# A change to a kernel

A Trainium2 kernel in Tile. Each change is traced through the code before it is run; then its result is given, and at the end why.

## The inputs

From the reference program:

~~~python
D_MODEL = 1024
BATCH = 1
SEQ = 256
DEPTH = 2
CHUNK = 64
D_MIX = D_MODEL
CONV_GROUPS = 8
CONV_GROUP_DIM = 64
W_CONV = CONV_GROUPS * CONV_GROUP_DIM
CONV_K = 3
LRU_HEADS = 8
LRU_HEAD_DIM = 64
W_LRU = LRU_HEADS * LRU_HEAD_DIM
LRU_CONV_K = 4
RG_C = 8.0
D_IN_TOT = 3 * W_CONV + 2 * W_LRU
D_FF = 3584
N_EXPERTS = 8
TOP_K = 2
N_DENSE = (DEPTH + 1) // 2
N_MOE = DEPTH // 2
EPS = 1e-6
kernel_name = "hybrid_shortconv_rglru_moe_trunk"
_drawn_inputs = setup_inputs
def setup_inputs(seed: int = 0) -> dict:
    key = jax.random.key(seed)
    ks = jax.random.split(key, 24)
    f32 = jnp.float32
    nrm = lambda k, shape, fan_in: jax.random.normal(k, shape, f32) * (fan_in ** -0.5)
    u = jax.random.uniform(ks[11], (DEPTH, W_LRU), f32, minval=0.9, maxval=0.999)
    a0 = u ** (1.0 / RG_C)
    lam = jnp.log(a0) - jnp.log1p(-a0)
    return {
        "x": jax.random.normal(ks[0], (BATCH, SEQ, D_MODEL), f32),
        "norm_mix": 1.0 + 0.02 * jax.random.normal(ks[1], (DEPTH, D_MODEL), f32),
        "norm_ffn": 1.0 + 0.02 * jax.random.normal(ks[2], (DEPTH, D_MODEL), f32),
        "norm_final": 1.0 + 0.02 * jax.random.normal(ks[3], (D_MODEL,), f32),
        "w_in": nrm(ks[4], (DEPTH, D_MODEL, D_IN_TOT), D_MODEL),
        "conv_w": nrm(ks[5], (DEPTH, CONV_K, W_CONV), CONV_K),
        "lru_conv_w": nrm(ks[6], (DEPTH, LRU_CONV_K, W_LRU), LRU_CONV_K),
        "lru_conv_b": 0.02 * jax.random.normal(ks[7], (DEPTH, W_LRU), f32),
        "lru_wa": nrm(ks[8], (DEPTH, LRU_HEADS, LRU_HEAD_DIM, LRU_HEAD_DIM), LRU_HEAD_DIM),
        "lru_ba": 0.02 * jax.random.normal(ks[9], (DEPTH, W_LRU), f32),
        "lru_wx": nrm(ks[10], (DEPTH, LRU_HEADS, LRU_HEAD_DIM, LRU_HEAD_DIM), LRU_HEAD_DIM),
        "lru_bx": 0.02 * jax.random.normal(ks[12], (DEPTH, W_LRU), f32),
        "lru_lambda": lam,
        "w_out": nrm(ks[13], (DEPTH, D_MIX, D_MODEL), D_MIX),
        "ffn_w_gate": nrm(ks[14], (N_DENSE, D_MODEL, D_FF), D_MODEL),
        "ffn_w_up": nrm(ks[15], (N_DENSE, D_MODEL, D_FF), D_MODEL),
        "ffn_w_down": nrm(ks[16], (N_DENSE, D_FF, D_MODEL), D_FF),
        "w_router": nrm(ks[17], (N_MOE, D_MODEL, N_EXPERTS), D_MODEL),
        "moe_w_gate": nrm(ks[18], (N_MOE, N_EXPERTS, D_MODEL, D_FF), D_MODEL),
        "moe_w_up": nrm(ks[19], (N_MOE, N_EXPERTS, D_MODEL, D_FF), D_MODEL),
        "moe_w_down": nrm(ks[20], (N_MOE, N_EXPERTS, D_FF, D_MODEL), D_FF),
    }
def setup_inputs(seed=0):
    import zlib
    import numpy as np
    out = dict(_drawn_inputs(seed))
    spreads = {}
    factors = {'norm_final': 8.996, 'lru_ba': 26.99, 'lru_bx': 8.0}
    for name, (base, spread) in spreads.items():
        noise = np.random.default_rng([zlib.crc32(name.encode()), seed]).standard_normal(out[name].shape)
        drawn = base * np.exp(spread * noise) if base else spread * noise
        out[name] = __import__('jax').numpy.asarray(drawn.astype(out[name].dtype))
    for name, factor in factors.items():
        out[name] = (out[name] * factor).astype(out[name].dtype)
    return out
~~~

## The kernel

This version passes the check below. Parts that the changes do not touch are left out, as marked.

~~~python
from contextlib import ExitStack
import concourse.bass as bass
import concourse.tile as tile
from concourse import mybir
from concourse._compat import with_exitstack
F32 = mybir.dt.float32
F16 = mybir.dt.float16
I32 = mybir.dt.int32
AF = mybir.ActivationFunctionType
OP = mybir.AluOpType
PSUM = bass.MemoryType.PSUM
P = 128
T = 256
D = 1024
KD = D // P
NE = 8
NG = 14
CAP = 80
EPS = 1e-6
SX = 16.0
SY = 4.0
SW = 256.0
IN_SCALE = 1.0 / (SX * SW)
OUT_SCALE = 1.0 / (SY * SW)
RAW = 11
SPLIT = 9
MOE = 28 + 3 * NG
SPARE = (("gw", "ig"), ("a", "th"), ("cs", "r"))
LEAD = (7.0, 3.0)
FIRST_SPARE = MOE + 9 + RAW
_SMALL = {}
_n = 0
for _name, _w in (("nm", 16), ("nf", 16), ("nl", 8), ("cw", 24), ("lw", 32), ("lb", 8), ("ba", 8),
                  ("bx", 8), ("lam", 8), ("wr", 64)):
    _SMALL[_name] = (_n, _n + _w)
    _n += _w
NSMALL = _n
NORMS = 40
@with_exitstack
def trunk(ctx: ExitStack, tc: tile.TileContext, x, w, small, gates, last, out):
    nc = tc.nc
    V, S, PE, G = nc.vector, nc.scalar, nc.tensor, nc.gpsimd
    const = ctx.enter_context(tc.tile_pool(name="const", bufs=1))
    rawp = ctx.enter_context(tc.tile_pool(name="rawp", bufs=RAW))
    spl = ctx.enter_context(tc.tile_pool(name="spl", bufs=SPLIT))
    wk = ctx.enter_context(tc.tile_pool(name="wk", bufs=1))
    pp = ctx.enter_context(tc.tile_pool(name="pp", bufs=4, space=PSUM))
    def t4(n, shape=(P, 4, T), dt=F32, **kw):
        return wk.tile(list(shape), dt, name=n, tag=n, **kw)
    def mm(shape=(P, 2, T), dt=F32):
        return pp.tile(list(shape), dt, name="mm", tag="mm", bufs=4)
    def acc(shape=(P, 2, T), dt=F32):
        return pp.tile(list(shape), dt, name="acc", tag="acc", bufs=4)
    xT = t4("xT", (P, KD, T))
    for k in range(0, KD, 2):
        nc.sync.dma_start(xT[:, k:k + 2], x[:, k:k + 2])
    sm = const.tile([P, NSMALL], F32, name="sm")
    nc.sync.dma_start(sm[:, :NORMS], small[:, :NORMS])
    par = {n: sm[:, a:b] for n, (a, b) in _SMALL.items()}
    raw, parts = {}, {}
    state = {"loaded": 0, "split": 0, "experts": False}
    NT = w.shape[0]
    def load(upto):
        while state["loaded"] < min(upto, NT, NT if state["experts"] else FIRST_SPARE):
            i = state["loaded"]
            at = i - FIRST_SPARE
            if 0 <= at < len(SPARE):
                raw[i] = [(slice(j * 1024, (j + 1) * 1024), t4(n, (P, 1024))) for j, n in enumerate(SPARE[at])]
            else:
                t = rawp.tile([P, 2048], F32, name="raw")
                raw[i] = [(sl, t[:, sl]) for sl in pieces(i)]
            for sl, t in raw[i]:
                nc.sync.dma_start(t, w[i][:, sl])
            state["loaded"] += 1
    def pieces(i):
        n = 2 if i in (0, NT - 2, NT - 1) else 1
        return [slice(j * 2048 // n, (j + 1) * 2048 // n) for j in range(n)]
    def split_pieces(r, t, step=2048):
        for sl, src in r:
            n = sl.stop - sl.start
            for k in range(0, n, step):
                to = slice(sl.start + k, sl.start + min(k + step, n))
                yield t[:, 0, to], t[:, 1, to], src[:, k:min(k + step, n)]
    def heads(r, t, step=2048):
        for hi, _, src in split_pieces(r, t, step):
            S.activation(hi, src, AF.Copy, scale=SW)
    def tails(r, t, step=2048):
        for hi, lo, src in split_pieces(r, t, step):
            V.scalar_tensor_tensor(lo, src, SW, hi, op0=OP.mult, op1=OP.subtract)
    def split_tile(i, r):
        t = spl.tile([P, 2, 2048], F16, name="hl")
        for piece in split_pieces(r, t):
            hi, lo, src = piece
            S.activation(hi, src, AF.Copy, scale=SW)
            V.scalar_tensor_tensor(lo, src, SW, hi, op0=OP.mult, op1=OP.subtract)
        parts[i] = [t[:, 0], t[:, 1]]
    def whole(i):
        return i >= MOE and (i - MOE) % 6 == 5
    def split(upto):
        while state["split"] < min(upto, NT):
            i = state["split"]
            load(i + 1)
            if whole(i):
                parts[i] = [t[:, k:k + D] for _, t in raw.pop(i) for k in range(0, t.shape[1], D)]
            else:
                split_tile(i, raw.pop(i))
            state["split"] += 1
            load(i + 1 + RAW)
    def gate_weights(l):
        t = t4("gw", (P, 2, 4, P))
        nc.sync.dma_start(t, gates[:, l])
        return t
    load(3)
    nc.sync.dma_start(sm[:, NORMS:], small[:, NORMS:])
    load(4)
    gw = {0: gate_weights(0)}
    load(RAW)
    jp = const.tile([P, P], I32, name="jp")
    G.iota(jp, pattern=[[1, P]], base=0, channel_multiplier=-1)
    identf = const.tile([P, P], F32, name="identf")
    V.tensor_scalar(identf, jp, 0.0, None, op0=OP.is_equal)
    onesf = const.tile([P, 1], F32, name="onesf")
    V.memset(onesf, 1.0)
    early = const.tile([P, 1], F32, name="early")
    S.activation(early, onesf, AF.Sqrt)
    nsp = const.tile([P, 8], F32, name="nsp")
    psp = const.tile([P, 8], F32, name="psp")
    lws = const.tile([P, 32], F32, name="lws")
    wrg = const.tile([P, KD, NE], F32, name="wrg")
    def constants():
        lam = par["lam"]
        lt = const.tile([P, 6, 8], F32, name="lt")
# ... lines 133 to 150 left out
    nrm = {}
    def squares(ssq, sqs):
        V.tensor_tensor(sqs[0], sqs[0], sqs[1], op=OP.add)
        V.tensor_tensor(sqs[0][:, 0:2], sqs[0][:, 0:2], sqs[0][:, 2:4], op=OP.add)
        V.tensor_tensor(ssq, sqs[0][:, 0], sqs[0][:, 1], op=OP.add)
    def rows(sqs):
        ms = acc((P, 2))
        for n, sq in enumerate(sqs):
            for c in range(2):
                PE.matmul(ms[:, c:c + 1], sq[:, c * P:(c + 1) * P], onesf, start=(n == 0 and c == 0),
                          stop=(n == len(sqs) - 1), skip_group_check=True)
        sd = wk.tile([P, 2], F32, name="sd", bufs=2)
        r = wk.tile([P, 2], F32, name="rn", bufs=2)
        V.tensor_scalar(sd, ms, 1.0 / (D * SX * SX), EPS / (SX * SX), op0=OP.mult, op1=OP.add)
        S.activation(sd, sd, AF.Sqrt)
        V.reciprocal(r, sd)
        return r, sd
    def spread(cols, o):
        for c in range(2):
            PE.transpose(o[:, c * P:(c + 1) * P], cols[:, c:c + 1].to_broadcast([P, P]), identf)
    def limited(sd):
        sdl = wk.tile([P, 2], F32, name="sdl", bufs=2)
        rl = wk.tile([P, 2], F32, name="rl", bufs=2)
        V.tensor_scalar(sdl, sd, 1.0 / (8.0 * SX), None, op0=OP.max)
        V.reciprocal(rl, sdl)
        o = mm((P, T))
        spread(rl, o)
        rs = wk.tile([P, T], F32, name="rs", bufs=2)
        S.activation(rs, o, AF.Copy)
        nrm["rs"], nrm["sdl"] = rs, sdl
    def chunk(h, k, gcol, scale):
        xs = wk.tile([P, T], F32, name="xs", bufs=2)
        V.scalar_tensor_tensor(xs, xT[:, k], gcol[:, k:k + 1], scale, op0=OP.mult, op1=OP.mult)
        S.activation(h[:, 0, k], xs, AF.Copy)
        V.tensor_tensor(h[:, 1, k], xs, h[:, 0, k], op=OP.subtract)
# ... lines 186 to 199 left out
    def residual(accs, gcol):
        sqs = [t4("uc"), t4("r")]
        h = t4("h", (P, 2, KD, T), F16)
        for d in range(KD):
            V.scalar_tensor_tensor(xT[:, d], accs[d // 2][:, d % 2], OUT_SCALE, xT[:, d], op0=OP.mult, op1=OP.add)
            chunk(h, d, gcol, nrm["rs"])
            S.activation(sqs[d // 4][:, d % 4], xT[:, d], AF.Square)
        got = {}
        def sums():
            ssq = wk.tile([P, T], F32, name="ssq")
            squares(ssq, sqs)
            r, sd = rows([ssq])
            q = wk.tile([P, 2], F32, name="q", bufs=2)
            V.scalar_tensor_tensor(q, r, IN_SCALE, nrm["sdl"], op0=OP.mult, op1=OP.mult)
            got["q"], got["sd"] = q, sd
        def finish():
            o = acc((P, T))
            spread(got["q"], o)
            nrm["rr"] = wk.tile([P, T], F32, name="rr", bufs=2)
            S.activation(nrm["rr"], o, AF.Copy)
            return got["sd"]
        return h, sums, finish
    def both(row):
        return row[:, None, :].to_broadcast([P, 2, T])
    def mm3(o, wt, cols, a_hi, a_lo, start, stop):
        PE.matmul(o, wt[0][:, cols], a_hi, start=start, stop=False, skip_group_check=True)
        PE.matmul(o, wt[0][:, cols], a_lo, start=False, stop=False, skip_group_check=True)
        PE.matmul(o, wt[1][:, cols], a_hi, start=False, stop=stop, skip_group_check=True)
    pos = {"t": 0}
    def take(n=1):
        i = pos["t"]
        pos["t"] += n
        return list(range(i, i + n))
    def proj(h, look):
        (i,) = take()
        split(i + 1)
        wt = parts.pop(i)
        o = mm()
        for k in range(KD):
            for c in range(2):
                mm3(o[:, c], wt, slice(k * 256 + c * P, k * 256 + (c + 1) * P), h[:, 0, k], h[:, 1, k],
                    start=(k == 0 and c == 0), stop=(k == KD - 1))
        split(i + 1 + look)
        return o
    def mixer(l, h, sums, finish, later):
# ... lines 245 to 254 left out
        uc = t4("uc")
# ... lines 256 to 269 left out
        ge = t4("ge")
# ... lines 271 to 278 left out
        if rr is not None:
            rr2 = wk.tile([P, T], F32, name="rr2")
            V.tensor_tensor(rr2, rr, rr, op=OP.mult)
        cs = t4("cs")
        def c_gate(s):
            o = proj(h, 2)
            sl = slice(2 * s, 2 * s + 2)
            if rr is not None:
                V.tensor_tensor(cs[:, sl], o, both(rr2), op=OP.mult)
            else:
                S.activation(cs[:, sl], o, AF.Copy, scale=IN_SCALE * IN_SCALE)
        c_gate(0)
        r, ig = t4("r"), t4("ig")
# ... lines 292 to 297 left out
        a, th = t4("a"), t4("th")
# ... lines 299 to 303 left out
        V.tensor_tensor(ig, ig, uc, op=OP.mult)
        V.scalar_tensor_tensor(th, a2, 1.0, th, op0=OP.add, op1=OP.mult)
# ... lines 306 to 308 left out
        V.tensor_tensor(th, th, ig, op=OP.mult)
        flat = lambda t: t.rearrange("p j t -> p (j t)")
        hs = t4("uc")
        V.tensor_tensor_scan(flat(hs), flat(a), flat(th), 0.0, op0=OP.mult, op1=OP.add)
        yb = wk.tile([P, 2, 4, T], F16, name="yb", tag="ge")
        yf = t4("r")
        V.scalar_tensor_tensor(yf, hs, SY, ge, op0=OP.mult, op1=OP.mult)
# ... lines 316 to 329 left out
        yc = wk.tile([P, 2, 4, T], F16, name="yc", tag="cs")
# ... lines 331 to 337 left out
        accs = [acc() for _ in range(4)]
        for n, kk in enumerate((4, 6, 0, 2)):
            (i,) = take()
            split(i + 1)
            wt = parts.pop(i)
            order = [(q, d) for q in range(2) for d in range(KD)]
            if n == 3:
                order = [(q, d) for d in range(KD) for q in range(2)]
            for q, d in order:
                y, k = (yb, kk + q - 4) if kk >= 4 else (yc, kk + q)
                mm3(accs[d // 2][:, d % 2], wt, slice(q * D + d * P, q * D + (d + 1) * P), y[:, 0, k], y[:, 1, k],
                    start=(n == 0 and q == 0 and d % 2 == 0), stop=(n == 3 and q == 1))
            split(i + 3)
        return accs
    def gate_up(ig, iu, h, n, between=None):
        if isinstance(iu, int) and iu < MOE:
            split(iu + 1)
        wts = [parts.pop(ig), parts.pop(iu)]
        if 4 * n <= 512:
            banks = [mm((P, 2, 2, n))]
            o = [[banks[0][:, a, c] for c in range(2)] for a in range(2)]
            first = {(0, 0)}
        else:
            banks = [mm((P, 2, n)) for _ in range(2)]
            o = [[banks[c][:, a] for c in range(2)] for a in range(2)]
            first = {(0, 0), (0, 1)}
        for a in range(2):
            for k in range(KD):
                for c in range(2):
                    mm3(o[a][c], wts[a], slice(k * 256 + c * P, k * 256 + (c + 1) * P), h(0, k), h(1, k),
                        start=(k == 0 and (a, c) in first), stop=(k == KD - 1))
            if a == 0 and between is not None:
                between()
        return banks
    def hidden(banks, n, hd, rr=None, tags=("ssq", "rr2")):
        for b, bank in enumerate(banks):
            if rr is not None:
                gu = wk.tile([P, 2, T], F32, name="gu", tag=("uc", "ge")[b])
                V.tensor_tensor(gu, bank, both(rr), op=OP.mult)
                bank, scale, sg, hf = gu, 1.0, gu[:, 0], gu[:, 1]
            else:
                shape = list(bank.shape[:1]) + list(bank.shape[2:])
                scale = IN_SCALE
                sg, hf = [wk.tile(shape, F32, name=f"sg{i}", tag=t) for i, t in enumerate(tags)]
            S.activation(sg, bank[:, 0], AF.Silu, scale=scale)
            if hd.dtype == F32:
                V.scalar_tensor_tensor(hd, bank[:, 1], scale * SY * SW, sg, op0=OP.mult, op1=OP.mult)
                continue
            V.scalar_tensor_tensor(hf, bank[:, 1], scale * SY, sg, op0=OP.mult, op1=OP.mult)
            sl = slice(0, 2) if len(banks) == 1 else b
            S.activation(hd[:, 0, sl], hf, AF.Copy)
            V.tensor_tensor(hd[:, 1, sl], hf, hd[:, 0, sl], op=OP.subtract)
        return hd
    def ffn(l, h, sums, finish, later):
        hh = lambda part, k: h[:, part, k]
        accs = []
        def down(g, i, hd):
            split(i + 1)
            wt = parts.pop(i)
            if g == 0:
                accs.extend(acc() for _ in range(4))
            order = [(c, d) for c in range(2) for d in range(KD)]
            if g == NG - 1:
                order = [(c, d) for d in range(KD) for c in range(2)]
            for c, d in order:
                mm3(accs[d // 2][:, d % 2], wt, slice(c * D + d * P, c * D + (d + 1) * P), hd[:, 0, c], hd[:, 1, c],
                    start=(g == 0 and c == 0 and d % 2 == 0), stop=(g == NG - 1 and c == 1))
        def space(g):
            return wk.tile([P, 2, 2, T], F16, name="hd", tag=("cs", "a", "th")[g % 3])
        waiting = []
        for g in range(NG):
            ig, iu, idn = take(3)
            banks = gate_up(ig, iu, hh, T, finish if g == 1 else None)
            split(idn + 1 + 3)
            if g == 0:
                sums()
                held = (banks, idn)
                continue
            if g == 1:
                waiting.append((0, held[1], hidden(held[0], T, space(0), nrm["rr"])))
                later()
            hd = hidden(banks, T, space(g), nrm["rr"])
            waiting.append((g, idn, hd))
            if 0 < g < NG - 1:
                down(*waiting.pop(0))
        while waiting:
            down(*waiting.pop(0))
        return accs
    def moe(l, accs, extra_load):
# ... lines 427 to 431 left out
        B = lambda n, *s, dt=F32: wk.tile([P, *s], dt, name=n)
        half = D // 2
        def yts(c, q):
            return xT[:, 4 * q + c:4 * q + c + 3:2]
        hg = wk.tile([P, 2, 2, D], F16, name="hg", tag="h")
        lg, slot, sel = B("lg", 2, NE), B("slot", 2, NE), B("sel", 2, NE, dt=F16)
        rS = B("rS", 2)
        def another(i, step):
            t = spl.tile([P, 2, 2048], F16, name="hl")
            parts[i] = [t[:, 0], t[:, 1]]
            return list(split_pieces(raw.pop(i), t, step))
        def head(piece):
            S.activation(piece[0], piece[2], AF.Copy, scale=SW)
        def tail(piece):
            V.scalar_tensor_tensor(piece[1], piece[2], SW, piece[0], op0=OP.mult, op1=OP.subtract)
        def routing():
# ... lines 448 to 451 left out
            ssq = wk.tile([P, T], F32, name="ssq")
            xg = [t4("uc"), t4("ge")]
            sqs = {}
            def residual_chunk(d):
                V.scalar_tensor_tensor(xT[:, d], accs[d // 2][:, d % 2], OUT_SCALE, xT[:, d], op0=OP.mult, op1=OP.add)
                for c in range(2):
                    PE.matmul(logit[:, c], xT[:, d, c * P:(c + 1) * P], wrg[:, d], start=(d == 0 and c == 0),
                              stop=(d == KD - 1), skip_group_check=True)
            def square(d):
                sqs[d] = ssq if d == 0 else wk.tile([P, T], F32, name="sq", tag=("xs", "rs", "rr")[d % 3], bufs=2)
                S.activation(sqs[d], xT[:, d], AF.Square)
            def add(d):
                V.tensor_tensor(ssq, ssq, sqs[d], op=OP.add)
            for p in range(4):
# ... lines 466 to 479 left out
            rk, sd = B("rk", 2, NE), wk.tile([P, 2], F32, name="sd", bufs=2)
# ... lines 481 to 498 left out
            def turn(q, c):
                tr = turned[q, c] = (acc if (q, c) == (1, 1) else mm)((P, half))
                for z in range(4):
                    PE.transpose(tr[:, z * P:(z + 1) * P], xg[q][:, z, c * P:(c + 1) * P], identf)
                S.activation(hg[:, c, 0, q * half:(q + 1) * half], tr, AF.Copy, scale=rS[:, c:c + 1])
            def rest(q, c):
                sl = slice(q * half, (q + 1) * half)
                V.scalar_tensor_tensor(hg[:, c, 1, sl], turned[q, c], rS[:, c:c + 1], hg[:, c, 0, sl], op0=OP.mult,
                                       op1=OP.subtract)
# ... lines 508 to 531 left out
        lists, got, hes = {}, {}, {}
        def gather_lists(e):
            lists[e] = wk.tile([P, 2, CAP], F16, name="oh", tag="rs", bufs=2)
            for c in range(2):
                V.tensor_scalar(lists[e][:, c], iota1, slot[:, c, e:e + 1], None, op0=OP.is_equal)
            hes[e] = wk.tile([P, KD, 2, CAP], F16, name="he", tag=("uc", "ge")[e % 2])
        def gather_products(e, q):
            o = got[e, q] = mm((P, 2, 2, CAP))
            for z in range(2):
                k = 2 * q + z
                for part in range(2):
                    for c in range(2):
                        PE.matmul(o[:, z, part], hg[:, c, part, k * P:(k + 1) * P], lists[e][:, c],
                                  start=(z == 0 and part == 0 and c == 0), stop=(c == 1), skip_group_check=True)
        def gather_parts(e, q):
            S.activation(hes[e][:, 2 * q:2 * q + 2], got.pop((e, q)), AF.Copy)
        comb = B("comb", 2, NE)
        def softmax():
            mx, ex, sv = B("mx", 2), B("ex", 2, NE), B("sv", 2)
            V.tensor_reduce(mx, lg, axis=mybir.AxisListType.X, op=OP.max)
            V.tensor_tensor(ex, lg, mx[:, :, None].to_broadcast([P, 2, NE]), op=OP.subtract)
            for c in range(2):
                V.tensor_scalar(ex[:, c], ex[:, c], rS[:, c:c + 1], 1.0 / SX, op0=OP.mult, op1=OP.mult)
            S.activation(ex, ex, AF.Exp)
            V.tensor_tensor(ex, ex, sel, op=OP.mult)
            V.tensor_reduce(sv, ex, axis=mybir.AxisListType.X, op=OP.add)
            V.reciprocal(sv, sv)
            V.tensor_scalar(sv, sv, 1.0 / SY, None, op0=OP.mult)
            V.tensor_tensor(comb, ex, sv[:, :, None].to_broadcast([P, 2, NE]), op=OP.mult)
        most, mx1, mxi, each = B("most", NE), B("mx1", 1), B("mxi", 1, dt=I32), B("each", NE, dt=I32)
        def lengths():
            total = mm((P, NE))
            for c in range(2):
                PE.matmul(total, onesq, sel[:, c], start=(c == 0), stop=(c == 1))
            V.tensor_copy(most, total)
            V.tensor_reduce(mx1, most, axis=mybir.AxisListType.X, op=OP.max)
            V.tensor_copy(mxi, mx1)
            V.tensor_copy(each, most)
        def turn_back(q):
            o = mm((P, 2, T))
            for c in range(2):
                for z in range(2):
                    PE.transpose(o[:, c, z * P:(z + 1) * P], xT[:, 2 * q + z, c * P:(c + 1) * P], identf)
            S.activation(xT[:, 2 * q:2 * q + 2], o, AF.Copy)
        sgt, back = {}, {}
        def scatter_turn(e):
            back[e] = mm((CAP, T))
            for c in range(2):
                PE.matmul(back[e][:, c * P:(c + 1) * P], lists[e][:, c], identh, start=(c == 0), stop=(c == 1),
                          skip_group_check=True)
        def scatter_copy(e):
            sgt[e] = wk.tile([CAP, T], F16, name="sgt", tag="rr", bufs=2)
            S.activation(sgt[e], back.pop(e), AF.Copy)
        steps = [(e, g) for e in range(NE) for g in range(NG)]
        eaccs = {}
        def down(e, g, i, hd):
            wt = parts.pop(i)
            if g == 0:
                eaccs[e] = [acc((CAP, half)) for _ in range(2)]
            if whole(i):
                for c in range(2):
                    for q in range(2):
                        PE.matmul(eaccs[e][q], hd[:, c], wt[c][:, q * half:(q + 1) * half], start=(g == 0 and c == 0),
                                  stop=(g == NG - 1 and c == 1), skip_group_check=True)
                return
            for c in range(2):
                for part, wpart in ((0, 0), (0, 1), (1, 0)):
                    for q in range(2):
                        PE.matmul(eaccs[e][q], hd[:, part, c], wt[wpart][:, c * D + q * half:c * D + (q + 1) * half],
                                  start=(g == 0 and c == 0 and part == 0 and wpart == 0),
                                  stop=(g == NG - 1 and c == 1 and part == 1), skip_group_check=True)
        def evacuate(e):
            ye = wk.tile([CAP, 2, D], F16, name="ye", tag="r")
            for q in range(2):
                sl = slice(q * half, (q + 1) * half)
                S.activation(ye[:, 0, sl], eaccs[e][q], AF.Copy, scale=OUT_SCALE * SY)
                V.scalar_tensor_tensor(ye[:, 1, sl], eaccs[e][q], OUT_SCALE * SY, ye[:, 0, sl], op0=OP.mult,
                                       op1=OP.subtract)
            return ye
        def combine(e, ye, c=None):
            for c in range(2) if c is None else (c,):
                for q in range(2):
                    o = mm((P, half))
                    for part in range(2):
                        PE.matmul(o, sgt[e][:, c * P:(c + 1) * P], ye[:, part, q * half:(q + 1) * half],
                                  start=(part == 0), stop=(part == 1))
                    V.scalar_tensor_tensor(yts(c, q), o.rearrange("p (n t) -> p n t", n=2), comb[:, c, e:e + 1],
                                           yts(c, q), op0=OP.mult, op1=OP.add)
        todo = {"heads": MOE + 10, "tails": MOE + 10, "n": 9}
        halves = {}
        def next_heads():
            while todo["heads"] < NT and whole(todo["heads"]):
                i = todo["heads"]
                parts[i] = [t[:, k:k + D] for _, t in raw.pop(i) for k in range(0, t.shape[1], D)]
                todo["heads"] += 1
            i = todo["heads"]
            if i == NT:
                return
            todo["heads"] += 1
            t = spl.tile([P, 2, 2048], F16, name="hl")
            halves[i] = (raw.pop(i), t)
            heads(*halves[i])
            parts[i] = [t[:, 0], t[:, 1]]
        def next_tails():
            while todo["tails"] < NT and whole(todo["tails"]):
                todo["tails"] += 1
            i = todo["tails"]
            if i == NT:
                return
            todo["tails"] += 1
            todo["n"] += 1
            tails(*halves.pop(i))
            load(i + 1 + RAW + len(SPARE))
        def groups():
            ready = None
            for n, (e, g) in enumerate(steps):
                ig, iu, idn = take(3)
                he = hes[e]
                bank = gate_up(ig, iu, lambda part, k: he[:, k, part], CAP)[0]
                if ready is not None and n > 1:
                    combine(*ready, c=(g - 1))
                    if g == 2:
                        ready = None
                if g == 4:
                    scatter_turn(e)
                if n == 1:
                    lengths()
                if e == 0 and 5 <= g < 9:
                    turn_back(g - 5)
                if 8 <= g < 12 and e + 1 < NE:
                    gather_products(e + 1, g - 8)
                if n:
                    down(*before)
                used = 2 * (n + 1) + (n + 1) // 2
                lead = LEAD[0] + (LEAD[1] - LEAD[0]) * n / (len(steps) - 1)
                k = max(1 if n == 0 else 0, used + int(lead) - todo["n"])
                sg, hf = [wk.tile([P, 2, CAP], F32, name=f"sg{j}", tag=t) for j, t in enumerate(("ssq", "rr2"))]
                hd = wk.tile([P, 2, CAP] if whole(idn) else [P, 2, 2, CAP], F32 if whole(idn) else F16, name="hdm",
                             tag="xs", bufs=2)
                for j in range(k + 2):
                    if j < k:
                        next_heads()
                    if j == 0:
                        S.activation(sg, bank[:, 0], AF.Silu, scale=IN_SCALE)
                    if j < k:
                        next_tails()
                    if j == 0:
                        V.scalar_tensor_tensor(hd if whole(idn) else hf, bank[:, 1],
                                               IN_SCALE * SY * (SW if whole(idn) else 1.0), sg, op0=OP.mult,
                                               op1=OP.mult)
                    if j == 1 and not whole(idn):
                        S.activation(hd[:, 0], hf, AF.Copy)
                        V.tensor_tensor(hd[:, 1], hf, hd[:, 0], op=OP.subtract)
                if n and before[1] == NG - 1:
                    ready = (before[0], evacuate(before[0]))
                if g == 4:
                    scatter_copy(e)
                if n == 3:
                    softmax()
                if g == 7 and e + 1 < NE:
                    gather_lists(e + 1)
                if 8 <= g < 12 and e + 1 < NE:
                    gather_parts(e + 1, g - 8)
                if n == 4:
                    counts["longest"] = nc.values_load(mxi[0:1, 0:1], min_val=0, max_val=T)
                if e == NE - 1 and g == 0:
                    extra_load()
                before = (e, g, idn, hd)
            return before
        counts = {}
        with tc.manual_schedule(engines={mybir.EngineType.PE, mybir.EngineType.DVE, mybir.EngineType.Activation}):
            routing()
            before = groups()
        longest = counts["longest"]
        with tc.If(longest > CAP):
            over = B("over", 2, NE)
            V.tensor_scalar(over, slot, float(CAP), OUT_SCALE * SY, op0=OP.is_gt, op1=OP.mult)
            V.tensor_tensor(over, over, comb, op=OP.mult)
            h = spl.tile([P, 2, KD, T], F16, name="hall", tag="hl")
            for c in range(2):
                for k in range(KD):
                    o = mm((P, 2, P))
                    for part in range(2):
                        PE.matmul(o[:, part], hg[:, c, part, k * P:(k + 1) * P], identh, start=(part == 0),
                                  stop=(part == 1), skip_group_check=True)
                    S.activation(h[:, :, k, c * P:(c + 1) * P], o, AF.Copy)
            hh = lambda part, k: h[:, part, k]
            for e in range(NE):
                count = nc.values_load(each[0:1, e:e + 1], min_val=0, max_val=T)
                with tc.If(count > CAP):
                    with tc.For_i(0, NG, 1) as g:
                        for n in range(3):
                            r = rawp.tile([P, 2048], F32, name="raw")
                            at = g * 3 + (base + e * NG * 3 + n)
                            nc.sync.dma_start(r, w[bass.ds(at, 1)].rearrange("o p c -> (o p) c"))
                            split_tile(("spill", n), [(slice(0, 2048), r)])
                        banks = gate_up(("spill", 0), ("spill", 1), hh, T)
                        hd = hidden(banks, T, wk.tile([P, 2, 2, T], F16, name="hds", tag="gw"), tags=("uc", "ge"))
                        wt = parts.pop(("spill", 2))
                        for c in range(2):
                            for q in range(2):
                                o = mm((P, half))
                                for z in range(2):
                                    for n, (part, wpart) in enumerate(((0, 0), (0, 1), (1, 0))):
                                        PE.matmul(o, hd[:, part, z, c * P:(c + 1) * P],
                                                  wt[wpart][:, z * D + q * half:z * D + (q + 1) * half],
                                                  start=(z == 0 and n == 0), stop=(z == 1 and n == 2))
                                V.scalar_tensor_tensor(yts(c, q), o.rearrange("p (n t) -> p n t", n=2),
                                                       over[:, c, e:e + 1], yts(c, q), op0=OP.mult, op1=OP.add)
        ready = B("ready", 1)
        S.activation(ready, xT[:, 0, 0:1], AF.Square)
        S.activation(ready, ready, AF.Sqrt)
        down(*before)
        combine(NE - 1, evacuate(NE - 1))
        return yts
    def routing_constants():
        V.tensor_scalar(upto, jp, 0.0, None, op0=OP.is_ge)
        V.memset(onesq, 1.0)
        V.tensor_scalar(identh, jp, 0.0, None, op0=OP.is_equal)
        G.iota(earlier, pattern=[[1, NE], [-1, NE]], base=0, channel_multiplier=0, allow_small_or_imprecise_dtypes=True)
        V.tensor_scalar(earlier, earlier, 0.0, None, op0=OP.is_gt)
        G.iota(iota1, pattern=[[1, CAP]], base=1, channel_multiplier=0, allow_small_or_imprecise_dtypes=True)
    upto = const.tile([P, P], F16, name="upto")
    onesq = const.tile([P, P], F16, name="onesq")
    identh = const.tile([P, P], F16, name="identh")
    earlier = const.tile([P, NE, NE], F32, name="earlier")
    iota1 = const.tile([P, CAP], F32, name="iota1")
    late = {}
    def gl_load():
        late["gl"] = t4("cs", (P, D))
        nc.sync.dma_start(late["gl"], last.partition_broadcast(P))
    nm, nf = par["nm"], par["nf"]
    h, sd = first_norm(nm[:, 0:8])
    V.tensor_scalar(lws, par["lw"], IN_SCALE, None, op0=OP.mult)
    def later0(sd):
        constants()
        limited(sd)
    accs = mixer(0, h, None, lambda: sd, later0)
    h, sums, finish = residual(accs, nf[:, 0:8])
    def later1():
        routing_constants()
        limited(nrm["sd1"])
    def finish1():
        nrm["sd1"] = finish()
    gw[1] = gate_weights(1)
    accs = ffn(0, h, sums, finish1, later1)
    h, sums, finish = residual(accs, nm[:, 8:16])
    accs = mixer(1, h, sums, finish, lambda sd: None)
    yts = moe(1, accs, gl_load)
    gl = late["gl"]
    half = D // 2
    fs = wk.tile([P, 2, 2], F32, name="fs")
    fr = wk.tile([P, 2], F32, name="fr")
    for c in range(2):
        for q in range(2):
            junk = t4(("a", "th")[q], (P, half))
            S.activation(junk.rearrange("p (n t) -> p n t", n=2), yts(c, q), AF.Square, accum_out=fs[:, c, q:q + 1])
        V.tensor_tensor(fr[:, c:c + 1], fs[:, c, 0:1], fs[:, c, 1:2], op=OP.add)
        V.tensor_scalar(fr[:, c:c + 1], fr[:, c:c + 1], 1.0 / D, EPS, op0=OP.mult, op1=OP.add)
        S.activation(fr[:, c:c + 1], fr[:, c:c + 1], AF.Sqrt)
        V.reciprocal(fr[:, c:c + 1], fr[:, c:c + 1])
        ot = t4(("uc", "ge")[c], (P, D))
        for q in range(2):
            sl = slice(q * half, (q + 1) * half)
            V.tensor_tensor(ot[:, sl].rearrange("p (n t) -> p n t", n=2), yts(c, q),
                            gl[:, sl].rearrange("p (n t) -> p n t", n=2), op=OP.mult)
        for q in range(2):
            sl = slice(q * half, (q + 1) * half)
            if q == 0:
                S.activation(ot[:, sl], ot[:, sl], AF.Copy, scale=fr[:, c:c + 1])
            else:
                V.tensor_scalar(ot[:, sl], ot[:, sl], fr[:, c:c + 1], None, op0=OP.mult)
            nc.sync.dma_start(out[c * P:(c + 1) * P, sl], ot[:, sl])
def _stream(np, inputs):
    f = lambda n: np.ascontiguousarray(inputs[n], dtype=None)
    w_in, w_out = f("w_in"), f("w_out")
    tiles = []
    def mix(l):
        a = w_in[l].reshape(KD, P, 5, 2, 256)[:, :, [3, 4, 0, 2, 1]]
        tiles.append(a.transpose(2, 3, 1, 0, 4).reshape(10, P, 2048))
        b = w_out[l].reshape(4, 2, P, D)[[2, 3, 0, 1]]
        tiles.append(b.transpose(0, 2, 1, 3).reshape(4, P, 2048))
    def swiglu(wg, wu, wd):
        n = wg.shape[0]
        a = [m.reshape(n, KD, P, NG, 256).transpose(0, 3, 2, 1, 4).reshape(n, NG, 1, P, 2048) for m in (wg, wu)]
        a.append(wd.reshape(n, NG, 2, P, D).transpose(0, 1, 3, 2, 4).reshape(n, NG, 1, P, 2048))
        tiles.append(np.concatenate(a, axis=2).reshape(n * NG * 3, P, 2048))
    mix(0)
    swiglu(f("ffn_w_gate"), f("ffn_w_up"), f("ffn_w_down"))
    mix(1)
    swiglu(f("moe_w_gate")[0], f("moe_w_up")[0], f("moe_w_down")[0])
    return np.concatenate(tiles, axis=0)
def _layout(np, inputs):
    a = lambda n: np.asarray(inputs[n])
    cols = lambda m: m.reshape(-1, P).T
    conv = lambda m: m.reshape(2, -1, 4, P).transpose(3, 0, 2, 1).reshape(P, -1)
    small = np.concatenate([
        cols(a("norm_mix")), cols(a("norm_ffn")), cols(a("norm_final")), conv(a("conv_w")), conv(a("lru_conv_w")),
        cols(a("lru_conv_b")), cols(a("lru_ba")), cols(a("lru_bx")), cols(a("lru_lambda")),
        a("w_router")[0].reshape(KD, P, NE).transpose(1, 0, 2).reshape(P, -1),
    ], axis=1)
    gates = np.zeros((P, 2, 2, 4, P), a("lru_wa").dtype)
    for n, name in enumerate(("lru_wa", "lru_wx")):
        m = a(name).reshape(2, 4, 2, 64, 64)
        for s in range(2):
            gates[s * 64:(s + 1) * 64, :, n, :, s * 64:(s + 1) * 64] = m[:, :, s].transpose(2, 0, 1, 3)
    x = a("x")[0].reshape(T, KD, P).transpose(2, 1, 0)
    return {"x": x, "w": _stream(np, inputs), "small": small, "gates": gates, "last": a("norm_final")}
def kernel(**inputs):
    import numpy as np
    import concourse.bacc as bacc
    from concourse.bass_utils import run_bass_kernel_spmd
    nc = bacc.Bacc("TRN2", target_bir_lowering=False, num_devices=1, dynamic_dma_scratch_size=1024)
    arrays, args = {}, []
    for name, v in _layout(np, inputs).items():
        v = np.ascontiguousarray(v)
        arrays[f"in_{name}"] = v
        args.append(nc.dram_tensor(f"in_{name}", v.shape, mybir.dt.from_np(v.dtype), kind="ExternalInput").ap())
    args.append(nc.dram_tensor("out_0", (T, D), F32, kind="ExternalOutput").ap())
# ... lines 851 to 855 left out
~~~

## The check

Each version is built for the chip and then run in the instruction-level simulator with its race detector on. The run must end, and the outputs must be finite and agree with the reference within bounds. A version can fail by a data race, a semaphore race, a deadlock, NaN or inf, wrong values, a read of memory that it has not written, or a refusal by the build. The simulator fills memory that was never written with NaN and refuses most reads of bytes that still belong to an earlier tile. Tile gives a tile its slot at its first write; tiles of one tag take their slots in the order in which the code first writes them, while other ready work may be reordered; a deadlock over slots is found when the kernel is built.

## Change 1, to the kernel above

~~~diff
--- before.py
+++ after.py
@@ -27,6 +27,8 @@
 MOE = 28 + 3 * NG
 SPARE = (("gw", "ig"), ("a", "th"), ("cs", "r"))
 LEAD = (7.0, 3.0)
+CLOSE = ((12, 2.0), (4, 1.0))
+REST = 3
 FIRST_SPARE = MOE + 9 + RAW
 _SMALL = {}
 _n = 0
@@ -73,7 +75,7 @@
                 nc.sync.dma_start(t, w[i][:, sl])
             state["loaded"] += 1
     def pieces(i):
-        n = 2 if i in (0, NT - 2, NT - 1) else 1
+        n = 2 if i in (0, NT - 3, NT - 2, NT - 1) else 1
         return [slice(j * 2048 // n, (j + 1) * 2048 // n) for j in range(n)]
     def split_pieces(r, t, step=2048):
         for sl, src in r:
@@ -361,13 +363,15 @@
             banks = [mm((P, 2, n)) for _ in range(2)]
             o = [[banks[c][:, a] for c in range(2)] for a in range(2)]
             first = {(0, 0), (0, 1)}
-        for a in range(2):
+        sided = not (isinstance(iu, int) and iu < MOE)
+        for t in range(2):
             for k in range(KD):
-                for c in range(2):
-                    mm3(o[a][c], wts[a], slice(k * 256 + c * P, k * 256 + (c + 1) * P), h(0, k), h(1, k),
+                for n in range(2):
+                    a, c = (n, t) if sided else (t, n)
+                    mm3(o[a][c], wts[t], slice(k * 256 + n * P, k * 256 + (n + 1) * P), h(0, k), h(1, k),
                         start=(k == 0 and (a, c) in first), stop=(k == KD - 1))
-            if a == 0 and between is not None:
-                between()
+            if t == 0 and between is not None:
+                between(*banks)
         return banks
     def hidden(banks, n, hd, rr=None, tags=("ssq", "rr2")):
         for b, bank in enumerate(banks):
@@ -608,15 +612,16 @@
                 V.scalar_tensor_tensor(ye[:, 1, sl], eaccs[e][q], OUT_SCALE * SY, ye[:, 0, sl], op0=OP.mult,
                                        op1=OP.subtract)
             return ye
-        def combine(e, ye, c=None):
-            for c in range(2) if c is None else (c,):
-                for q in range(2):
-                    o = mm((P, half))
-                    for part in range(2):
-                        PE.matmul(o, sgt[e][:, c * P:(c + 1) * P], ye[:, part, q * half:(q + 1) * half],
-                                  start=(part == 0), stop=(part == 1))
-                    V.scalar_tensor_tensor(yts(c, q), o.rearrange("p (n t) -> p n t", n=2), comb[:, c, e:e + 1],
-                                           yts(c, q), op0=OP.mult, op1=OP.add)
+        def add_up(e, ye, c, q):
+            o = mm((P, half))
+            for part in range(2):
+                PE.matmul(o, sgt[e][:, c * P:(c + 1) * P], ye[:, part, q * half:(q + 1) * half],
+                          start=(part == 0), stop=(part == 1))
+            V.scalar_tensor_tensor(yts(c, q), o.rearrange("p (n t) -> p n t", n=2), comb[:, c, e:e + 1],
+                                   yts(c, q), op0=OP.mult, op1=OP.add)
+        def combine(e, ye, c):
+            for q in range(2):
+                add_up(e, ye, c, q)
         todo = {"heads": MOE + 10, "tails": MOE + 10, "n": 9}
         halves = {}
         def next_heads():
@@ -642,9 +647,10 @@
             todo["n"] += 1
             tails(*halves.pop(i))
             load(i + 1 + RAW + len(SPARE))
-        def groups():
-            ready = None
-            for n, (e, g) in enumerate(steps):
+        later = {"ready": None}
+        def groups(begin, end):
+            ready, before = later["ready"], later.get("before")
+            for n, (e, g) in list(enumerate(steps))[begin:end]:
                 ig, iu, idn = take(3)
                 he = hes[e]
                 bank = gate_up(ig, iu, lambda part, k: he[:, k, part], CAP)[0]
@@ -664,6 +670,7 @@
                     down(*before)
                 used = 2 * (n + 1) + (n + 1) // 2
                 lead = LEAD[0] + (LEAD[1] - LEAD[0]) * n / (len(steps) - 1)
+                lead = min([lead] + [x for at, x in CLOSE if n >= len(steps) - at])
                 k = max(1 if n == 0 else 0, used + int(lead) - todo["n"])
                 sg, hf = [wk.tile([P, 2, CAP], F32, name=f"sg{j}", tag=t) for j, t in enumerate(("ssq", "rr2"))]
                 hd = wk.tile([P, 2, CAP] if whole(idn) else [P, 2, 2, CAP], F32 if whole(idn) else F16, name="hdm",
@@ -682,6 +689,9 @@
                     if j == 1 and not whole(idn):
                         S.activation(hd[:, 0], hf, AF.Copy)
                         V.tensor_tensor(hd[:, 1], hf, hd[:, 0], op=OP.subtract)
+                for j in range(used + (1 if n == len(steps) - 2 else 3) - todo["n"]):
+                    next_heads()
+                    next_tails()
                 if n and before[1] == NG - 1:
                     ready = (before[0], evacuate(before[0]))
                 if g == 4:
@@ -697,11 +707,85 @@
                 if e == NE - 1 and g == 0:
                     extra_load()
                 before = (e, g, idn, hd)
-            return before
+            later["ready"], later["before"] = ready, before
+        def last_group():
+            e, g = steps[-1]
+            ig, iu, idn = take(3)
+            he = hes[e]
+            pieces = {}
+            for i in (ig, iu):
+                t = spl.tile([P, 2, 2048], F16, name="hl")
+                pieces[i] = list(split_pieces(raw.pop(i), t))
+                parts[i] = [t[:, 0], t[:, 1]]
+            parts[idn] = [t[:, k:k + D] for _, t in raw.pop(idn) for k in range(0, t.shape[1], D)]
+            hd = wk.tile([P, 2, CAP], F32, name="hdl", tag="xs", bufs=2)
+            sg = wk.tile([P, 2, CAP], F32, name="sg0", tag="ssq")
+            def unit(bank, c):
+                S.activation(sg[:, c], bank[:, 0, c], AF.Silu, scale=IN_SCALE)
+                V.scalar_tensor_tensor(hd[:, c], bank[:, 1, c], IN_SCALE * SY * SW, sg[:, c], op0=OP.mult, op1=OP.mult)
+            def between(bank):
+                down(*later["before"])
+                for n, piece in enumerate(pieces[iu]):
+                    head(piece)
+                    tail(piece)
+                unit(bank, 0)
+            for piece in pieces[ig]:
+                head(piece)
+                tail(piece)
+            bank = gate_up(ig, iu, lambda part, k: he[:, k, part], CAP, between)[0]
+            unit(bank, 1)
+            ready = B("ready", 1)
+            S.activation(ready, onesf, AF.Sqrt)
+            wt = parts.pop(idn)
+            for c in range(2):
+                for q in range(2):
+                    PE.matmul(eaccs[e][q], hd[:, c], wt[c][:, q * half:(q + 1) * half], start=False, stop=(c == 1),
+                              skip_group_check=True)
+            ye = evacuate(e)
+            gl = late["gl"]
+            fs, pre = B("fs", 2, 2), B("pre", 2)
+            fr = B("fr", 2)
+            two = lambda t: t.rearrange("p (n t) -> p n t", n=2)
+            ots = [t4(("uc", "ge")[c], (P, D)) for c in range(2)]
+            def square(c, q):
+                junk = t4(("a", "th")[q], (P, half))
+                S.activation(two(junk), yts(c, q), AF.Square, accum_out=fs[:, c, q:q + 1])
+            def rms(c):
+                V.scalar_tensor_tensor(fr[:, c:c + 1], fs[:, c, 1:2], 1.0 / D, pre[:, c:c + 1], op0=OP.mult, op1=OP.add)
+                S.activation(fr[:, c:c + 1], fr[:, c:c + 1], AF.Sqrt)
+            def put(c):
+                for q in range(2):
+                    sl = slice(q * half, (q + 1) * half)
+                    if q == 0:
+                        S.activation(ots[c][:, sl], ots[c][:, sl], AF.Copy, scale=fr[:, c:c + 1])
+                    else:
+                        V.tensor_scalar(ots[c][:, sl], ots[c][:, sl], fr[:, c:c + 1], None, op0=OP.mult)
+                    nc.sync.dma_start(out[c * P:(c + 1) * P, sl], ots[c][:, sl])
+            def scaled(c, q):
+                sl = slice(q * half, (q + 1) * half)
+                V.tensor_tensor(two(ots[c][:, sl]), yts(c, q), two(gl[:, sl]), op=OP.mult)
+            for c in range(2):
+                for q in range(2):
+                    add_up(e, ye, c, q)
+                    square(c, q)
+                    if q == 0:
+                        if c == 1:
+                            rms(0)
+                        V.tensor_scalar(pre[:, c:c + 1], fs[:, c, 0:1], 1.0 / D, EPS, op0=OP.mult, op1=OP.add)
+            scaled(0, 0)
+            V.reciprocal(fr[:, 0:1], fr[:, 0:1])
+            scaled(0, 1)
+            put(0)
+            rms(1)
+            scaled(1, 0)
+            V.reciprocal(fr[:, 1:2], fr[:, 1:2])
+            scaled(1, 1)
+            put(1)
         counts = {}
-        with tc.manual_schedule(engines={mybir.EngineType.PE, mybir.EngineType.DVE, mybir.EngineType.Activation}):
+        ordered = {mybir.EngineType.PE, mybir.EngineType.DVE, mybir.EngineType.Activation}
+        with tc.manual_schedule(engines=ordered):
             routing()
-            before = groups()
+            groups(0, len(steps) - REST)
         longest = counts["longest"]
         with tc.If(longest > CAP):
             over = B("over", 2, NE)
@@ -721,12 +805,13 @@
                 with tc.If(count > CAP):
                     with tc.For_i(0, NG, 1) as g:
                         for n in range(3):
-                            r = rawp.tile([P, 2048], F32, name="raw")
                             at = g * 3 + (base + e * NG * 3 + n)
-                            nc.sync.dma_start(r, w[bass.ds(at, 1)].rearrange("o p c -> (o p) c"))
-                            split_tile(("spill", n), [(slice(0, 2048), r)])
+                            r = [(slice(j * 1024, (j + 1) * 1024), t4(t, (P, 1024))) for j, t in enumerate(SPARE[0])]
+                            for sl, t in r:
+                                nc.sync.dma_start(t, w[bass.ds(at, 1)].rearrange("o p c -> (o p) c")[:, sl])
+                            split_tile(("spill", n), r)
                         banks = gate_up(("spill", 0), ("spill", 1), hh, T)
-                        hd = hidden(banks, T, wk.tile([P, 2, 2, T], F16, name="hds", tag="gw"), tags=("uc", "ge"))
+                        hd = hidden(banks, T, wk.tile([P, 2, 2, T], F16, name="hds", tag="r"), tags=("a", "th"))
                         wt = parts.pop(("spill", 2))
                         for c in range(2):
                             for q in range(2):
@@ -738,12 +823,9 @@
                                                   start=(z == 0 and n == 0), stop=(z == 1 and n == 2))
                                 V.scalar_tensor_tensor(yts(c, q), o.rearrange("p (n t) -> p n t", n=2),
                                                        over[:, c, e:e + 1], yts(c, q), op0=OP.mult, op1=OP.add)
-        ready = B("ready", 1)
-        S.activation(ready, xT[:, 0, 0:1], AF.Square)
-        S.activation(ready, ready, AF.Sqrt)
-        down(*before)
-        combine(NE - 1, evacuate(NE - 1))
-        return yts
+        with tc.manual_schedule(engines=ordered):
+            groups(len(steps) - REST, len(steps) - 1)
+            last_group()
     def routing_constants():
         V.tensor_scalar(upto, jp, 0.0, None, op0=OP.is_ge)
         V.memset(onesq, 1.0)
@@ -774,34 +856,10 @@
     def finish1():
         nrm["sd1"] = finish()
     gw[1] = gate_weights(1)
-    accs = ffn(0, h, sums, finish1, later1)
+    accs = ffn(0, h, sums, lambda *_: finish1(), later1)
     h, sums, finish = residual(accs, nm[:, 8:16])
     accs = mixer(1, h, sums, finish, lambda sd: None)
-    yts = moe(1, accs, gl_load)
-    gl = late["gl"]
-    half = D // 2
-    fs = wk.tile([P, 2, 2], F32, name="fs")
-    fr = wk.tile([P, 2], F32, name="fr")
-    for c in range(2):
-        for q in range(2):
-            junk = t4(("a", "th")[q], (P, half))
-            S.activation(junk.rearrange("p (n t) -> p n t", n=2), yts(c, q), AF.Square, accum_out=fs[:, c, q:q + 1])
-        V.tensor_tensor(fr[:, c:c + 1], fs[:, c, 0:1], fs[:, c, 1:2], op=OP.add)
-        V.tensor_scalar(fr[:, c:c + 1], fr[:, c:c + 1], 1.0 / D, EPS, op0=OP.mult, op1=OP.add)
-        S.activation(fr[:, c:c + 1], fr[:, c:c + 1], AF.Sqrt)
-        V.reciprocal(fr[:, c:c + 1], fr[:, c:c + 1])
-        ot = t4(("uc", "ge")[c], (P, D))
-        for q in range(2):
-            sl = slice(q * half, (q + 1) * half)
-            V.tensor_tensor(ot[:, sl].rearrange("p (n t) -> p n t", n=2), yts(c, q),
-                            gl[:, sl].rearrange("p (n t) -> p n t", n=2), op=OP.mult)
-        for q in range(2):
-            sl = slice(q * half, (q + 1) * half)
-            if q == 0:
-                S.activation(ot[:, sl], ot[:, sl], AF.Copy, scale=fr[:, c:c + 1])
-            else:
-                V.tensor_scalar(ot[:, sl], ot[:, sl], fr[:, c:c + 1], None, op0=OP.mult)
-            nc.sync.dma_start(out[c * P:(c + 1) * P, sl], ot[:, sl])
+    moe(1, accs, gl_load)
 def _stream(np, inputs):
     f = lambda n: np.ascontiguousarray(inputs[n], dtype=None)
     w_in, w_out = f("w_in"), f("w_out")
@@ -811,15 +869,19 @@
         tiles.append(a.transpose(2, 3, 1, 0, 4).reshape(10, P, 2048))
         b = w_out[l].reshape(4, 2, P, D)[[2, 3, 0, 1]]
         tiles.append(b.transpose(0, 2, 1, 3).reshape(4, P, 2048))
-    def swiglu(wg, wu, wd):
+    def swiglu(wg, wu, wd, sided=False):
         n = wg.shape[0]
-        a = [m.reshape(n, KD, P, NG, 256).transpose(0, 3, 2, 1, 4).reshape(n, NG, 1, P, 2048) for m in (wg, wu)]
+        if sided:
+            a = [np.stack([wg, wu]).reshape(2, n, KD, P, NG, 2, P).transpose(1, 4, 5, 3, 2, 0, 6)
+                 .reshape(n, NG, 2, P, 2048)]
+        else:
+            a = [m.reshape(n, KD, P, NG, 256).transpose(0, 3, 2, 1, 4).reshape(n, NG, 1, P, 2048) for m in (wg, wu)]
         a.append(wd.reshape(n, NG, 2, P, D).transpose(0, 1, 3, 2, 4).reshape(n, NG, 1, P, 2048))
         tiles.append(np.concatenate(a, axis=2).reshape(n * NG * 3, P, 2048))
     mix(0)
     swiglu(f("ffn_w_gate"), f("ffn_w_up"), f("ffn_w_down"))
     mix(1)
-    swiglu(f("moe_w_gate")[0], f("moe_w_up")[0], f("moe_w_down")[0])
+    swiglu(f("moe_w_gate")[0], f("moe_w_up")[0], f("moe_w_down")[0], sided=True)
     return np.concatenate(tiles, axis=0)
 def _layout(np, inputs):
     a = lambda n: np.asarray(inputs[n])
~~~

### Trace

1. Hunks in order.
   - Constants `CLOSE` and `REST = 3` are new.
   - `pieces` also halves tile NT-3.
   - `gate_up` runs over weight tiles `t` and, for experts, walks `(a, c) = (n, t)`. `between` now receives the banks.
   - `combine` is split into `add_up(e, ye, c, q)`.
   - `groups(begin, end)` keeps state in `later`, caps `lead`, and has a new top-up loop (raw, `hl`).
   - `last_group` is new: tags `hl`, `xs`, `ssq`, `uc`, `ge`, `a`, `th`, the new tile `pre`, the tiles `fs`, `fr` from the old tail, and the output DMAs.
   - The spill path loads through `SPARE[0]` tags `gw`, `ig`; `hds` moves to `r`, and sg/hf to `a`, `th`.
   - The `If` now precedes the last three steps.
   - `finish1` is wrapped in a lambda, and the outer tail is removed.
   - `swiglu(..., sided=True)` gives the expert weights a new layout.

2. Do layout and indexing agree? The stack is reshaped to (2, n, KD, P, NG, 2, P), and `transpose(1, 4, 5, 3, 2, 0, 6)` gives (n, g, c, p, k, which, col). Tile c therefore holds column `k*256 + which*128 + col`. The code reads `wts[t]` at `k*256 + n*P` with a = n, c = t. Tile 0 with n = 1 is up, half 0, written to `o[1][0]`: consistent. The dense layer has `iu < MOE`, so `sided` is False and its layout is the old one. Spill `iu` is a tuple, so it is sided and reads the same new tiles. The loop name `n` shadows the parameter only after the banks exist.

3. Start flags. An expert bank is `(P, 2, 2, 80)`, 320 fp32, one bank, with `first = {(0, 0)}`. At t=0, k=0, n=0 the pair is (0,0), the first matmul in the bank. The others find clear bits and overwrite, as the Trainium skill's PSUM page states for groups on disjoint columns. In spill, `first = {(0,0),(0,1)}` with `o[a][c] = banks[c][:, a]`: t=0 starts bank 0, t=1 starts bank 1, each as that bank's first matmul. Both orders hold.

4. `between` callers. Dense g=1 calls `finish(*banks)`; the argument is `lambda *_: finish1()`. `last_group` has one bank and `between(bank)`. The arities match.

5. Split counts. `used` = 2(n+1) + (n+1)//2 counts gate/up tiles through n and split downs through n-1. At n=108 used = 218+54 = 272, and the top-up reaches 275: idn108, ig109, iu109 (offsets 326, 327, 328). Step 109 needs exactly these. At n=109 used = 220+55 = 275; k = 1, then two more, to 278: ig110, iu110, idn110. On the way `next_heads` passes offset 329 (329%6 = 5, whole) and fills `parts` for `down(109)` at step 110. At n=110 used = 222+55 = 277; k = 277+1-278 = 0 and the top-up range is 277+1-278 = 0. Offsets 333, 334, 335 stay raw, and `last_group` pops exactly those three. Offset 335%6 = 5, so the whole form for idn is right. At early steps, with lead from 7 down to 3, the top-up range is empty.

6. Can a raw load traced before the `If` wait on a release after it? By n=108 the last tail is offset 328, so `load(328+15)` is capped at the final tile, 335. Past the spares, rawp orders lag the index by 3 for all, so index 335 finds one of the 11 slots free once all raw tiles up to index 324 are released. 324 is ig108, split before step 108. 323 is whole and is read by `down(107)` in step 108. Slots 325–335 then fill exactly 11, and nothing in the `If` asks for `raw` any more because it uses `gw` and `ig`. The suspected deadlock does not arise.

7. `hl` slots at the `If`: three held, plus `hall`, plus three spill tiles, is 7 of 9. In `last_group`: idn110 plus two, 3 of 9.

8. Tags inside the `If`. `hes[7]` lives in `ge` and is still needed; spill no longer touches `uc` or `ge`. The `gw`, `ig`, `a`, `th` spare tiles are offsets 20 and 21, consumed in the early steps. `r` last held `ye` of expert 6, combined at g=1 and g=2 of expert 7, before g=10. `cs` holds `gl` and is untouched. `xs` holds `hd` of 108 and is untouched. `gw` is refilled three times a loop trip with one buffer; the split's reads are traced before the next fill, so the DMA waits on them. Sizes: `(P, 1024)` F32 is 4096 bytes, as for `gw` `(P,2,4,P)`; `hds` is 2048 bytes in a 4096-byte slot.

9. PSUM across the `If`: `eaccs[7]` holds two `acc` banks; spill uses only `mm` (two, then one), out of four. `scatter_copy(7)` ran at g=4, so no `mm` tile is still owed a read.

10. The riskiest new access: `unit(bank, 0)` reads half 0 between t=0 and t=1, while PE next writes half 1 of the same bank. Tile serializes same-bank pairs of two engines, so the t=1 matmuls wait for both reads. Does this wait form a cycle? ACT order: heads of ig, heads of iu, Silu. DVE: tails, then the product. PE: t=0, `down`, t=1. Silu needs only t=0; t=1 needs Silu, the product and the iu tails, all earlier. No cycle. The values read are complete: `stop` came at k=7.

11. `last_group` numerics. `hd` uses `IN_SCALE * SY * SW` as the whole branch in `groups` does, with F32 weights on both sides; `start=False` continues the group opened at g=0. `down(*later["before"])` is (7, 12, idn110, hd), with F16 parts. `ye` follows the final `stop`.

12. Norm tail. `pre` = fs0/D + EPS after `square(c, 0)`; `rms` adds fs1/D after `square(c, 1)`: `rms(0)` runs at c=1, q=0, after `square(0, 1)`. Each column gets sqrt, then reciprocal, then `put`. `scaled` writes `ots` before `put` reads it. `ots[1]` takes `ge` after the last gate matmul has read `he`. Each name is written before it is read. `add_up(7)` is the last write to each `yts(c, q)`, and the square is traced after it.

13. Removed code: the old `ready`, the final `down`, `combine` and the tail are all replaced; the output covers both c and both q. `moe` returns None and its result is unused. `pieces` inside `last_group` is a local dictionary, and `split_pieces` does not consult the outer name.

14. Space: the only added tag is `pre`, 8 bytes padded to 32. Visible pools come to about 226 000 of 228 352 bytes (224 KiB less the 1024 scratch), but constants, first_norm, mixer and routing are partly unseen, so no exact total can be formed; growth is one small tile, since `fs` and `fr` existed before.

15. Weighing: no fault is found on the printed lines. The tightest places are the 11 raw slots at the `If`, closed by the all-released index 324, and the half-bank read, closed by Tile's same-bank ordering. Residual risk lies in a second `manual_schedule` after the `If` and in the space margin. The forecast is that the version will pass.

Verdict before the run: it passes the check (chance of passing: 82 in 100).

### Result

The version deadlocked.

~~~text
DeadlockException: Deadlock detected!
Tile hall_18850 (needed by I-18846, BassTileConditionalBlock from kernel.py::790) is waiting for a slot of tag 'hl' of pool 'spl' (bufs=9); only 3 of that tag's slots are held (by hl_18728, hl_18839, hl_18842), but this control-flow block can't start until as many are free as its body uses.
If the tiles on a line above must be live at the same time, raise bufs= for their tag or give some of them another tag.
  line 913, in kernel: with tile.TileContext(nc) as tc:
~~~

## Trying a fix

The block at the `If` wants more `hl` slots than are free. 9 - 3 = 6 are free; the three holders fit the split tiles of idn108, ig109 and iu109, whose readers the change moved behind the `If`. Before it, the only step left over was the last, whose down tile is whole and takes no `hl`. Step 7 counted 1 + 3 tiles live at once, but the body asks for `hall` and, through `split_tile`, 8 x 3 = 24 tiles. Its stated need therefore exceeds six; the exact count is not printed. The repair has to bound the body's requests while keeping the three held tiles and the `If` where they are. Three spill tiles made once and shared by all experts leave 1 + 3 = 4 requests. Raising `bufs=9` would cost 8192 bytes a slot.

~~~diff
--- before.py
+++ after.py
@@ -90,6 +90,7 @@
         for hi, lo, src in split_pieces(r, t, step):
             V.scalar_tensor_tensor(lo, src, SW, hi, op0=OP.mult, op1=OP.subtract)
-    def split_tile(i, r):
-        t = spl.tile([P, 2, 2048], F16, name="hl")
+    def split_tile(i, r, t=None):
+        if t is None:
+            t = spl.tile([P, 2, 2048], F16, name="hl")
         for piece in split_pieces(r, t):
             hi, lo, src = piece
@@ -801,4 +802,7 @@
                     S.activation(h[:, :, k, c * P:(c + 1) * P], o, AF.Copy)
             hh = lambda part, k: h[:, part, k]
+            spill = [spl.tile([P, 2, 2048], F16, name="hls", tag="hl") for _ in range(3)]
+            for t in spill:
+                V.memset(t, 0.0)
             for e in range(NE):
                 count = nc.values_load(each[0:1, e:e + 1], min_val=0, max_val=T)
@@ -810,5 +814,5 @@
                             for sl, t in r:
                                 nc.sync.dma_start(t, w[bass.ds(at, 1)].rearrange("o p c -> (o p) c")[:, sl])
-                            split_tile(("spill", n), r)
+                            split_tile(("spill", n), r, spill[n])
                         banks = gate_up(("spill", 0), ("spill", 1), hh, T)
                         hd = hidden(banks, T, wk.tile([P, 2, 2, T], F16, name="hds", tag="r"), tags=("a", "th"))
~~~

Three held tiles and four in the body make seven of nine, whether the body is counted by tiles or by peak. The memsets give the shared tiles their slots in the outer body, before any nested block; each loop trip rewrites both halves before its matmuls read them. No space is added. The risks are another tag whose stated need is also too large, a space total resting on left-out lines, and a fault in the unrun tail that this deadlock hid. Chance of passing: 72 in 100.

The patched version passed the check.

The run confirms that four requests fit beside three held tiles; it does not give the body's own count, and the patched version was not run on a chip. The patch cures the fault and keeps `REST = 3`. It gives up fresh `hl` slots for each expert's spill tiles. No run tested the memsets alone, so their need is not proven. "Its stated need" in the cause is inexact: the message states no number. The need is not 25 slots either: the kernel before change 1 created the same 25 `hl` tiles in this body and passed with `bufs=9`. The runs leave a need of seven to nine slots.

## Why change 1 failed

The message gives the rule: a block cannot start "until as many are free as its body uses". Being live at the same time is not what counts in the body, since four live tiles would have fitted into the six free slots: `for e in range(NE):` is unrolled when the kernel is built, and each call of `split_tile` made a new tile. The slots that were missing could be released only by instructions behind the block that waited for them.

In the kernel before change 1 the whole `groups()` loop stood before the `If`, and the last down tile, 335, is whole, so no `hl` tile was held there.

On a chip. The build stops while the instructions are being ordered, so no program exists and nothing reaches a chip.

The trace in hindsight. Step 7 went wrong. It wrote "three held, plus `hall`, plus three spill tiles, is 7 of 9", which is a count of tiles live at one moment. It did not count the tiles that the unrolled expert loop creates, although an `If` is scheduled as one discrete unit and needs its slots before it starts.

The held count of three was right and agrees with the message. What was not asked is who releases those three. Step 6 looked for releases behind the `If` for `raw`, but not for `hl`.

Seven of nine is the count of the patched version, where the three spill tiles really are made once. Step 15 named raw and the half-bank read as the tightest places and left `hl` out.

To carry over. When work is moved behind a Tile `If`, count for each tag the tiles held across it that its body does not use and every tile that its body uses, unrolled loops included, but take no more than the tag's `bufs` for the body. The message's rule makes the block wait for all of the body's slots at once. A body that creates more tiles than `bufs` can still pass when no slot of the tag is held across it, as in the kernel before change 1.
